# A change to a kernel

A Trainium2 kernel in raw Bass. Each change is traced through the code before it is run; then its result is given, and at the end why.

## The inputs

From the reference program:

~~~python
D_MODEL = 2048
BATCH = 1
SEQ = 256
DEPTH = 2
N_MIXERS = 2
N_POOL_LAYERS = (DEPTH + 1) // 2
N_ATTN_LAYERS = DEPTH // 2
EPS = 1e-6
POOL_WINDOWS = (2, 4, 8, 16)
N_POOL_GROUPS = 4
POOL_GROUP_DIM = D_MODEL // N_POOL_GROUPS
POOL_IN = 2 * D_MODEL
N_HEADS = 16
HEAD_DIM = D_MODEL // N_HEADS
ATTN_WIDTH = N_HEADS * HEAD_DIM
ROT_DIM = HEAD_DIM // 4
IDX_HEADS = 16
IDX_DIM = 64
IDX_ROT = IDX_DIM // 4
ROPE_THETA = 500000.0
TOP_K_MAX = 256
Q_BLOCK = 128
ATTN_SPLITS = (ATTN_WIDTH, 2 * ATTN_WIDTH, 3 * ATTN_WIDTH, 4 * ATTN_WIDTH,
               4 * ATTN_WIDTH + IDX_HEADS * IDX_DIM,
               4 * ATTN_WIDTH + IDX_HEADS * IDX_DIM + IDX_DIM)
ATTN_IN = 4 * ATTN_WIDTH + IDX_HEADS * IDX_DIM + IDX_DIM + IDX_HEADS
DEPTH_2 = 1
M_HEADS = 4
M_HEAD_DIM = 256
M_WIDTH = M_HEADS * M_HEAD_DIM
M_CHUNK = 128
CONV_WIDTH = 4
A_HEADS = 8
A_HEAD_DIM = 128
A_WIDTH = A_HEADS * A_HEAD_DIM
MOBA_BLOCK = 256
MOBA_TOPK = 3
ROPE_THETA_2 = 10000.0
D_FF = 4 * D_MODEL
def setup_inputs(seed=0):
    out = dict(first_inputs(seed))
    for name, value in second_inputs(seed + 1).items():
        if name != "x":
            out[name + "_2"] = value
    return out
def setup_inputs(seed=0):
    import zlib
    import numpy as np
    out = dict(_drawn_inputs(seed))
    spreads = {}
    factors = {'norm_g': 4.995, 'conv_b_2': 8.0, 'i_bias_2': 64.0}
    for name, (base, spread) in spreads.items():
        noise = np.random.default_rng([zlib.crc32(name.encode()), seed]).standard_normal(out[name].shape)
        drawn = base * np.exp(spread * noise) if base else spread * noise
        out[name] = __import__('jax').numpy.asarray(drawn.astype(out[name].dtype))
    for name, factor in factors.items():
        out[name] = (out[name] * factor).astype(out[name].dtype)
    return out
~~~

## The kernel

This version passes the check below. Parts that the changes do not touch are left out, as marked.

~~~python
from contextlib import ExitStack, contextmanager
import concourse.bass as bass
import numpy as np
from concourse import mybir
F32 = mybir.dt.float32
F32R = mybir.dt.float32r
I32 = mybir.dt.int32
ALU = mybir.AluOpType
ACT = mybir.ActivationFunctionType
P = 128
S = 256
NT = S // P
D = 2048
KC = D // P
NBLK = 512
KPC = 2
CPB = KC // KPC
RAW = 8
SPL = 4
AHEAD = 3
EPS = 1e-6
HD = 128
CAUS = P + S
# ... lines 24 to 34 left out
C_ID, C_TRI, C_CUM, C_ONE, C_FRQ = 0, 128, 512, 640, 768
FRQ1, FRQI, FRQ2 = 16, 8, 64
C_ALL = C_FRQ + FRQ1 + FRQI + FRQ2
PHASES = {}
def _plan():
# ... lines 40 to 45 left out
    ):
        PHASES[name] = (b, a, blocks)
# ... lines 48 to 53 stand in the diff
    for name, jobs, split in (
        ("norm0", 4, True), ("pool_v", 4, True), ("group", 4, True), ("norm1", 4, True), ("idx_q", 2, False),
# ... lines 56 to 59 left out
        JOBS[name], SPLITS[name] = n, s
# ... lines 61 to 71 left out
class Chain:
    def __init__(self, eng, sem):
        self.eng, self.sem, self.n, self.off = eng, sem, 0, 0
# ... lines 75 to 79 left out
    def loop(self, first, last, per):
        start = self.n
        with self.eng.Fori(first, last) as b:
            self.off = (b - first) * per if per else 0
            yield b
        assert self.n - start == per, f"{self.n - start} steps, not {per}"
        self.n, self.off = start + per * (last - first), 0
# ... lines 87 to 93 stand in the diff
        def sem(name):
            return ctx.enter_context(nc.semaphore(name))
# ... lines 96 to 100 left out
        XA, XB = (xa_hi, xa_lo), (xb_hi, xb_lo)
        T = sb("T", [P, 4, 2 * D])
        stage = sb("stage", [P, NT, NBLK])
        tmp = sb("tmp", [P, 4, S])
        wide = sb("wide", [P, D])
        probs_t = sb("probs_t", [P, 2, CAUS])
# ... lines 107 to 113 stand in the diff
        csil = sb("csil", [P, KC])
        scl = sb("scl", [P, 2, KC])
# ... lines 116 to 126 left out
        ps = ctx.enter_context(nc.psum_tensor("ps", [P, 8, 512], F32))
        ident, tri, cum = con[:, C_ID:C_ID + P], con[:, C_TRI:C_TRI + CAUS], con[:, C_CUM:C_CUM + P]
        ones, freqs = con[:, C_ONE:C_ONE + P], con[:, C_FRQ:C_ALL]
        def tok(i, cols=D, at=0):
            return T[:, i, at:at + NT * cols].rearrange("p (t n) -> p t n", t=NT)
        def feat(i, n=KC):
            return T[:, i, 0:n * S].rearrange("p (f t) -> p f t", t=S)
        T0, T1, T2, T3 = (tok(i) for i in range(4))
# ... lines 135 to 141 stand in the diff
        m_v, m_o = T1[:, :, 0:1024], T1[:, :, 1024:2048]
        m_num = T[:, 2, 0:2048].rearrange("p (h t n) -> p h t n", h=M_HEADS, t=NT)
        a_v = tok(3, 1024)
        probs = tmp[:].rearrange("p f t -> p (f t)")[:, 0:2 * CAUS].rearrange("p (b n) -> p b n", b=2)
# ... lines 146 to 152 left out
        C_, G0, G1, PSC, MIXP, FFNP, CVB, MLN = (vec1[:, 16 * i:16 * i + 16] for i in range(8))
        def job_bank(n):
            return n % 2 * 2 + 4 if isinstance(n, int) else 4
        landed = [sem(f"landed{i}") for i in range(RAW)]
        hi_ready, lo_ready, w_used = sem("hi_ready"), sem("lo_ready"), sem("w_used")
        acc_free = sem("acc_free")
# ... lines 159 to 172 stand in the diff
        sc_ready, relu_ready, sc_used = sem("sc_ready"), sem("relu_ready"), sem("sc_used")
        lg_ready, masked, exp_ready = sem("lg_ready"), sem("masked"), sem("exp_ready")
        pt_ready, pt_copied, pv_ready, o_done = sem("pt_ready"), sem("pt_copied"), sem("pv_ready"), sem("o_done")
        conv_in, conv_done = sem("conv_in"), sem("conv_done")
# ... lines 177 to 192 left out
        up = plain(w_up_2[0], 0)
        SOURCES = {
            "pool_v": plain(pool_w_in[0], 0), "pool_gate": plain(pool_w_in[0], D), "group": src_group,
            "pool_out": plain(pool_w_out[0], 0), "idx_q": plain(attn_w_in[0], IDX_COL),
            "idx_kw": narrow(attn_w_in[0], IDX_COL + 1024, 80), "qk": plain(attn_w_in[0], 0),
            "v": plain(attn_w_in[0], 2 * D), "gate": plain(attn_w_in[0], 3 * D), "attn_out": plain(attn_w_out[0], 0),
            "m_qk": plain(w_in_2[0], 0), "m_v": plain(w_in_2[0], 2048), "m_o": plain(w_in_2[0], 3072),
# ... lines 200 to 203 left out
        FB, FA, _ = PHASES["ffn"]
# ... lines 205 to 223 stand in the diff
                (0, 64, 16, norm_mix_pre_2[0]), (0, 80, 16, norm_ffn_pre_2[0]), (0, 96, 16, conv_b_2[0]),
                (0, 112, 8, mlstm_norm_2[0]), (1, 0, 16, conv_w_2[0, 0]), (1, 16, 16, conv_w_2[0, 1]),
                (1, 32, 16, conv_w_2[0, 2]), (1, 48, 16, conv_w_2[0, 3]),
            ):
                sp.dma_start(stage[row:row + n, v, 0:P], src.rearrange("(r n) -> r n", n=P)).then_inc(vec_landed, 16)
            with nc.allow_non_contiguous_dma(reason="a position to a partition"):
                for i, pos in enumerate((positions, positions_2)):
# ... lines 231 to 259 stand in the diff
                load_phase(name)
# ... lines 261 to 265 left out
                load_phase(name)
# ... lines 267 to 279 stand in the diff
            with sp.Fori(0, 3) as i:
# ... lines 281 to 288 left out
            sp.wait_ge(out_stored, 16 * NT)
        @block.gpsimd
        def _(pool):
            def tokens(dram):
# ... lines 293 to 306 stand in the diff
            pool.wait_ge(combined, 8)
            widen(final_g.rearrange("(a n) -> a n", a=1))
            pool.wait_ge(res_done, 1)
            pool.dma_start(tokens(resid[1]), T0[:]).then_inc(res_stored, 16)
# ... lines 311 to 318 left out
        def _(act):
# ... lines 320 to 329 left out
            def split(n, s, X, g, src):
                act.wait_ge(tp_evac, n + 1)
                nc.scalar.copy(X[0][:, bass.ds(g * 4, 4), :], src).then_inc(xh_ready, 1)
            def blk(B, hooks=None, last=False):
                for o in range(AHEAD, CPB if last else CPB + AHEAD):
                    hi(B, o)
                    if hooks and o in hooks:
                        hooks[o]()
            def phase(name, each, job=None):
                B0, A0, n = PHASES[name]
                blk(B0)
                each(0, B0, A0)
                if n > 1:
                    with act.Fori(1, n) as b:
                        blk(b + B0, {6: lambda: job(b - 1)} if job else None)
                        each(b, b + B0, b + A0)
                if job:
                    job(n - 1)
            def splits(name, X):
# ... lines 349 to 360 left out
            act.wait_ge(vec_done, 1)
# ... lines 362 to 379 stand in the diff
                hi(0, o)
            def pool_v(b, B, A):
                act.wait_ge(tp_ready, b + JOBS["pool_v"])
# ... lines 383 to 388 stand in the diff
            for o in range(AHEAD, CPB + AHEAD):
# ... lines 390 to 399 left out
                def each(b, B, A):
                    act.wait_ge(tp_ready, job)
                    act.wait_ge(combined, b + COMBINED[name])
                    evac(stage[:], A, B * CPB + CPB)
# ... lines 404 to 408 left out
            def to_stage(name, norm=None, cols=NBLK):
                def each(b, B, A):
                    act.wait_ge(tp_ready, b + JOBS[name])
                    if norm:
                        act.wait_ge(x_ready, SPLITS[norm] + 4)
                    evac(stage[:, :, 0:cols], A, B * CPB + CPB, cols=cols)
                return each
# ... lines 416 to 418 left out
            for h in range(IDX_HEADS):
# ... lines 420 to 422 left out
                nc.scalar.activation(probs[:, h % 2, :], ps[:, 4 + h % 4, 0:CAUS], ACT.Relu).then_inc(relu_ready, 1)
            phase("qk", to_stage("qk"))
# ... lines 425 to 430 stand in the diff
                if i >= 2 or h >= DSA_HEADS:
                    act.wait_ge(pv_ready, h - 1)
                nc.scalar.copy(probs_t[:, i % 2, :], ps[:, 6 + i % 2, 0:CAUS]).then_inc(pt_copied, 1)
# ... lines 434 to 455 left out
            def conv_silu(b):
                act.wait_ge(conv_in, b + 1)
                nc.scalar.activation(feat(0)[:, bass.ds(b * 4, 4), :], tmp[:], ACT.Silu).then_inc(conv_done, 1)
            act.wait_ge(res_stored, 32)
            phase("m_qk", to_stage("m_qk", "norm2"), conv_silu)
            phase("m_v", lambda b, B, A: evac(m_v[:, :, bass.ds(b * NBLK, NBLK)], A, B * CPB + CPB))
            phase("m_o", lambda b, B, A: evac(m_o[:, :, bass.ds(b * NBLK, NBLK)], A, B * CPB + CPB, ACT.Sigmoid))
            B0, A0, _ = PHASES["m_if"]
            blk(B0)
            act.wait_ge(tp_ready, JOBS["m_qk"] + 4)
# ... lines 466 to 495 left out
            def branch(b, first=False):
                B, A = b + B0, b * 2 + A0
# ... lines 498 to 517 left out
            def up(e, half, B, A, after=None):
                for h in range(2):
                    def mid():
                        split(e * 2 + (J + h - 1), e * 2 + (X0 + h - 1), XB, (2 * half + h - 1) % 4, tmp[:])
                    blk(B + h, {6: mid} if h == 1 or after == "up" else None)
                    act.wait_ge(tp_ready, e * 2 + (J + h))
                    if after == "norm":
                        act.wait_ge(x_ready, X0)
                    elif after is None:
                        act.wait_ge(combined, e * 4 + (C0 - 4))
                    evac(stage[:], A + h, (B + h) * CPB + CPB, ACT.Relu)
# ... lines 529 to 553 left out
        def _(dve):
            step = Chain(dve, dve_step)
            tt, ts, stt = nc.vector.tensor_tensor, nc.vector.tensor_scalar, nc.vector.scalar_tensor_tensor
            def lo(B, o):
# ... lines 558 to 578 stand in the diff
            def leave(n, dst, scale=None, shift=None, bank=None):
                dve.wait_ge(tp_ready, n + 1)
                p0 = job_bank(n) if bank is None else bank
                src = ps[:, p0:p0 + 2, :].rearrange("p b (f t) -> p (b f) t", t=S)
# ... lines 583 to 595 left out
                def out(b):
                    leave(b + JOBS[name], tmp[:], None if scale is None else scale[:, bass.ds(b * 4, 4)])
# ... lines 598 to 612 left out
            def norm_jobs(name, X, scale, shift=None):
                bufs = (tmp[:], stage_f)
                for g in range(5):
                    if g < 4:
                        leave(JOBS[name] + g, bufs[g % 2], scale[:, 4 * g:4 * g + 4],
# ... lines 618 to 639 stand in the diff
            ang, turns = (tmp[:].rearrange("p f t -> p (f t)")[:, k * 512:k * 512 + NT * 88]
# ... lines 641 to 653 left out
            dve.sem_inc(sin_in, 1)
            dve.wait_ge(vec_tp, 1)
            step(nc.vector.tensor_copy(vec1[:, 0:120], ps[:, 4, 0:120]))
# ... lines 657 to 694 stand in the diff
                lo(B0, o)
# ... lines 696 to 703 left out
            for g in (2, 3):
                out(g)
                low(g)
# ... lines 707 to 733 stand in the diff
            dve.wait_ge(tp_ready, n + 1)
            nc.vector.tensor_copy(ki_t, ps[:, 4 + n % 2 * 2, 0:S]).then_inc(tp_evac, 1)
            step(nc.vector.tensor_copy(score, tri))
            for h in range(IDX_HEADS):
# ... lines 738 to 741 left out
                dve.sem_inc(sc_used, 1)
            def carry():
# ... lines 744 to 750 stand in the diff
                    carry()
                    step(nc.vector.match_replace(score[:, a:z], best[:, t, :], score[:, a:z], TAKEN))
# ... lines 753 to 759 stand in the diff
            phase("v")
            phase("gate")
            def attention(h0, e0, heads, name, g0, mask, gate):
                for i in range(heads + 4):
# ... lines 764 to 778 left out
                    if 2 <= i < heads + 2:
# ... lines 780 to 791 left out
                        dve.sem_inc(o_done, 1)
                        if j % 4 == 3:
                            dve.sem_inc(staged, 1)
            dve.wait_ge(acc_free, PHASES["gate"][1] + 4)
# ... lines 796 to 822 stand in the diff
            blk(B0)
            dve.wait_ge(acc_free, A0 + 1)
# ... lines 825 to 882 left out
            for n in range(2):
# ... lines 884 to 891 left out
                dve.sem_inc(staged, 1)
                leave(JOBS["mlstm"] + n, x_tmp, MLN[:, 4 * n:4 * n + 4], bank=2)
# ... lines 894 to 904 stand in the diff
            phase("g_a")
            B0, A0, n = PHASES["branch"]
            out, low = outs("branch", XB)
            def branch(b, first=False):
                B, A = b + B0, b * 2 + A0
# ... lines 910 to 925 left out
            out(3)
# ... lines 927 to 933 stand in the diff
                step(tt(T3[:, t, :], T3[:, t, :], T2[:, t, :], ALU.add))
            dve.sem_inc(res_done, 1)
# ... lines 936 to 940 left out
            def up(e, half, B, A, after=None):
                for h in range(2):
                    hooks = None
                    if h == 1 or after == "up":
                        j, g = e * 2 + (h - 1), (2 * half + h - 1) % 4
                        hooks = {5: lambda: leave(j + J, tmp[:]), 6: lambda: low_part(j + X0, XB, g, tmp[:])}
                    blk(B + h, hooks)
                    dve.wait_ge(acc_free, A + (h + 1))
                    tt(stage[:], stage[:], stage[:], ALU.mult).then_inc(staged, 1)
# ... lines 950 to 966 left out
            with step.loop(0, 3, 0) as i:
                up(i * 2 + 2, 0, i * 8 + (FB + 6), i * 12 + (FA + 8))
                dn(i * 2 + 1, 1, i * 8 + (FB + 8), i * 12 + (FA + 10))
                up(i * 2 + 3, 1, i * 8 + (FB + 10), i * 12 + (FA + 14))
# ... lines 971 to 977 stand in the diff
        @block.tensor
        def _(pe):
            mm = nc.tensor.matmul
# ... lines 981 to 992 left out
            def blk(B, A, X, free, mid=None, cols=NBLK):
                if free:
                    pe.wait_ge(acc_free, A - 1)
                for j in range(CPB):
                    chunk(B, j, X, KPC * j, A, j == 0, j == CPB - 1, cols)
                    if j == 3 and mid:
                        mid()
            def phase(name, X, job=None, cols=NBLK):
                B0, A0, n = PHASES[name]
                blk(B0, A0, X, A0 >= 2, cols=cols)
                if n > 1:
                    if A0 < 2:
                        blk(1 + B0, 1 + A0, X, False, (lambda: job(0)) if job else None)
                    with pe.Fori(2 if A0 < 2 else 1, n) as b:
                        blk(b + B0, b + A0, X, True, (lambda: job(b - 1)) if job else None)
                if job:
                    job(n - 1)
            def job(n, src, ready, value, bank=None):
                pe.wait_ge(ready, value)
                if bank is not None or not isinstance(n, int):
                    pe.wait_ge(tp_evac, n)
                elif n >= 2:
                    pe.wait_ge(tp_evac, n - 1)
                p0 = job_bank(n) if bank is None else bank
                for f in range(4):
                    for t in range(NT):
                        at = f % 2 * S + t * P
                        ins = nc.tensor.transpose(ps[:, p0 + f // 2, at:at + P], src[:, t, f * P:(f + 1) * P], ident)
                ins.then_inc(tp_ready, 1)
            def stage_job(name):
                return lambda b: job(b + JOBS[name], stage, staged, b + (STAGED[name] + 1))
            def norm_jobs(name, i, src):
                for g in range(4):
                    job(JOBS[name] + g, src[:, :, g * NBLK:(g + 1) * NBLK], xn_ready, i + 1)
            pe.wait_ge(vec_landed, 16 * 12)
            pe.wait_ge(in_landed, 16 * 5)
# ... lines 1029 to 1048 stand in the diff
                pe.wait_ge(acc_free, b + (PHASES["pool_v"][1] + 1))
                pe.wait_ge(tp_evac, n)
                p0 = job_bank(n)
                for f in range(4):
                    for u in range(NT):
                        ins = mm(ps[:, p0 + f // 2, f % 2 * S:f % 2 * S + S],
                                 stage[:, u, f * P:(f + 1) * P], amat[:, bass.ds(b, 1), u, :].rearrange("p a t -> p (a t)"),
# ... lines 1056 to 1065 stand in the diff
            for j in range(CPB):
                if j % 2 == 0:
                    pe.wait_ge(acc_free, A0 + j // 2 - 1)
                chunk(B0, j, XB, KPC * j, A0 + j // 2, j % 2 == 0, j % 2 == 1)
                if j in (5, 7):
                    group_job((j - 5) // 2)
            group_job(2)
# ... lines 1073 to 1078 stand in the diff
            phase("idx_kw", XB, cols=80)
            n = JOBS["idx_kw"]
# ... lines 1081 to 1086 left out
            for h in range(IDX_HEADS):
                if h >= 4:
                    pe.wait_ge(relu_ready, h - 3)
                rows = slice(h % 2 * 64, h % 2 * 64 + 64)
                for t, (a, z) in enumerate(((0, P), (P, CAUS))):
                    ins = mm(ps[:, 4 + h % 4, a:z], qi_t[rows, h // 2, t * P:(t + 1) * P], ki_t[rows, 0:z - a],
                             start=True, stop=True)
                ins.then_inc(sc_ready, 1)
# ... lines 1095 to 1100 stand in the diff
                    if i < heads:
                        h = h0 + i
# ... lines 1103 to 1177 left out
            def branch(b, first=False):
                for half in range(2):
                    A = b * 2 + (A0 + half)
# ... lines 1181 to 1195 left out
            def up(e, B, A, after=None):
                for h in range(2):
                    blk(B + h, A + h, XA, True, (lambda: ffn_job(e * 2 + (h - 1))) if h == 1 or after == "up" else None)
# ... lines 1199 to 1231 left out
    col = C_FRQ
    for theta, width, half in ((500000.0, 32, FRQ1), (500000.0, 16, FRQI), (10000.0, 128, FRQ2)):
# ... lines 1234 to 1243 left out
def kernel(**inputs):
# ... lines 1245 to 1247 left out
    arrays, args = {}, {}
    for name in _INS:
        a = np.ascontiguousarray(inputs[name])
        arrays[f"in_{name}"] = a
        args[name] = nc.dram_tensor(f"in_{name}", a.shape, mybir.dt.from_np(a.dtype), kind="ExternalInput").ap()
# ... lines 1253 to 1259 stand in the diff
    r = run_bass_kernel_spmd(nc, [arrays], core_ids=[0])
    return r.results[0]["out"]
~~~

## The check

Each version is built for the chip and then run in the instruction-level simulator with its race detector on. The run must end, and the outputs must be finite and agree with the reference within bounds. A version can fail by a data race, a semaphore race, a deadlock, NaN or inf, wrong values, a read of memory that it has not written, or a refusal by the build. The simulator fills memory that was never written with NaN and refuses most reads of bytes that still belong to an earlier tile. The race detector takes semaphore waits and drains, with what follows from them, as order. Queue order serves between TensorE's matmuls and transposes, except in the row-tile case below; on another engine it does not order a compute instruction's write after an earlier compute instruction's read, whatever the distance. It also counts as data races, when nothing orders them, two engines on one PSUM bank and 32-partition quadrant, reads included; two matmuls from different row tiles of one tiling mode into one bank and quadrant; and two Pool instructions in which different Q7 cores both read or both write the same 16 partitions, the cores being counted from each operand's start partition. A wait on an engine's compute instruction covers its earlier compute instructions. Most reads of SBUF or PSUM bytes last written under another tensor's name are refused, padding included.

## Change 1, to the kernel above

~~~diff
--- before.py
+++ after.py
@@ -48,6 +48,8 @@
         b, a = b + blocks, a + accs
     return b
 N_BLOCKS = _plan()
+RIDERS = {"pool_v": 2, "pool_gate": 3, "pool_out": 4, "v": 5}
+RIDE = {u: 2 * KC + 2 * KC * (u - 2) for u in RIDERS.values()}
 JOBS, SPLITS = {}, {}
 def _jobs():
     n = s = 0
@@ -87,7 +89,7 @@
 def build(nc, x, c, positions, norm_g, mod_w, mod_b, pool_w_in, pool_w_grp, pool_scale, pool_w_out, attn_w_in,
           attn_w_out, final_g, positions_2, norm_mix_pre_2, w_in_2, conv_w_2, conv_b_2, i_bias_2, f_bias_2,
           mlstm_norm_2, w_branch_m_2, w_branch_a_2, w_out_2, norm_mix_post_2, norm_ffn_pre_2, w_up_2, w_down_2,
-          norm_ffn_post_2, consts, windows, mod_rows, resid, out):
+          norm_ffn_post_2, consts, windows, gate_row, resid, out):
     with ExitStack() as ctx:
         def sb(name, shape, dt=F32):
             return ctx.enter_context(nc.sbuf_tensor(name, shape, dt))
@@ -107,7 +109,7 @@
         con = sb("con", [P, C_ALL])
         pick = sb("pick", [P, CAUS])
         vec1, vec2 = sb("vec1", [P, P]), sb("vec2", [P, P])
-        vec3 = sb("vec3", [P, 64])
+        vec3 = sb("vec3", [P, 2 * KC])
         rot = sb("rot", [P, 2, NT, FRQ1 + FRQI + FRQ2])
         posi = sb("posi", [P, 2, NT], I32)
         posf = sb("posf", [P, 2, NT])
@@ -135,7 +137,9 @@
         qk_t = T[:, 0:2, :].rearrange("p a (f t) -> p (a f) t", t=S)
         amat = T[:, 2, 0:4 * NT * S].rearrange("p (g u t) -> p g u t", g=4, u=NT)
         mod_raw = T[:, 1:3, :].rearrange("p a (s n) -> p (a s) n", n=D)
-        mod_acc = T[:, 3, :].rearrange("p (a n) -> p a n", a=2)
+        sum_first = T[:, 3, :].rearrange("p (a n) -> p a n", a=2)
+        mod_acc = [sum_first[:, 0], sum_first[:, 1], T[:, 0, 0:D], T[:, 0, D:2 * D], T[:, 0, 0:D], wide[:]]
+        ride_raw = T[:, 3, :].rearrange("p (s n) -> p s n", s=4)
         qi_t = feat(3, 8)
         ki_t = T[:, 3, 2048:2048 + S]
         score = T[:, 3, 2560:2560 + CAUS]
@@ -159,14 +163,15 @@
         staged, combined = sem("staged"), sem("combined")
         tp_ready, tp_evac, xh_ready, x_ready = sem("tp_ready"), sem("tp_evac"), sem("xh_ready"), sem("x_ready")
         dve_step, act_step = sem("dve_step"), sem("act_step")
-        in_landed, vec_landed, amat_landed = sem("in_landed"), sem("vec_landed"), sem("amat_landed")
+        in_landed, x_landed, vec_landed, amat_landed = sem("in_landed"), sem("x_landed"), sem("vec_landed"), sem("amat_landed")
         vec_tp, vec_done = sem("vec_tp"), sem("vec_done")
         csil_ready, sin_in, rot_ready = sem("csil_ready"), sem("sin_in"), sem("rot_ready")
         mod_landed = [sem(f"mod_landed{i}") for i in range(4)]
+        ride_landed = [sem(f"ride_landed{i}") for i in range(4)]
         mod_used, acc_zero, bias_landed = sem("mod_used"), sem("acc_zero"), sem("bias_landed")
-        mod_sum, row_ready, row_stored = sem("mod_sum"), sem("row_ready"), sem("row_stored")
-        rows_back, sq_done, ms_ready, root_ready, xn_ready = (
-            sem("rows_back"), sem("sq_done"), sem("ms_ready"), sem("root_ready"), sem("xn_ready"))
+        mod_sum, sum_taken, row_ready, row_stored = sem("mod_sum"), sem("sum_taken"), sem("row_ready"), sem("row_stored")
+        sq_done, ms_ready, root_ready, xn_ready = (
+            sem("sq_done"), sem("ms_ready"), sem("root_ready"), sem("xn_ready"))
         wide_landed, wide_used = sem("wide_landed"), sem("wide_used")
         res_landed, res_stored, res_done = sem("res_landed"), sem("res_stored"), sem("res_done")
         scl_ready, picked = sem("scl_ready"), sem("picked")
@@ -205,19 +210,23 @@
         block = ctx.enter_context(nc.Block())
         @block.sync
         def _(sp):
-            def load(src, name_b, b, j, B, first=False, cols=NBLK):
+            def load(src, b, j, B, first=False, cols=NBLK):
                 if not first:
                     sp.wait_ge(lo_ready, B * CPB + (j + 1 - RAW))
                 sp.dma_start(raw[:, j, :, 0:cols], src(b, j)).then_inc(landed[j], 16)
             def load_phase(name, cols=NBLK):
                 B0, _, n = PHASES[name]
-                src = SOURCES[name]
+                src, u = SOURCES[name], RIDERS.get(name)
                 for j in range(CPB):
-                    load(src, name, 0, j, B0, first=B0 == 0, cols=cols)
+                    load(src, 0, j, B0, first=B0 == 0, cols=cols)
+                    if u:
+                        ride(u, 0, j, first=u == 2 and j < 4)
                 if n > 1:
                     with sp.Fori(1, n) as b:
                         for j in range(CPB):
-                            load(src, name, b, j, b + B0, cols=cols)
+                            load(src, b, j, b + B0, cols=cols)
+                            if u:
+                                ride(u, b, j)
             sp.dma_start(con[:], consts).then_inc(in_landed, 16)
             for v, row, n, src in (
                 (0, 0, 16, c[0]), (0, 16, 16, norm_g[0]), (0, 32, 16, norm_g[1]), (0, 48, 16, pool_scale[0]),
@@ -231,29 +240,21 @@
                     sp.dma_start(posi[:, i, :], pos[0].rearrange("(t p) -> p t", p=P)).then_inc(in_landed, 16)
             for i, bias in enumerate((i_bias_2, f_bias_2)):
                 sp.dma_start(ifb[:, 4 * i:4 * i + 4], bias[0:1, :].to_broadcast([P, 4])).then_inc(in_landed, 16)
-            mw = mod_w.rearrange("i (k p) (u n) -> p i u k n", p=P, n=D)
-            mb = mod_b.rearrange("i (u n) -> (i u) n", n=D)
-            def third(u, first=False):
-                sp.wait_ge(acc_zero, u + 1)
-                sp.dma_start(mod_acc[0:1, bass.ds(u % 2, 1), :], mb[bass.ds(u, 1), :].unsqueeze(1)
-                             ).then_inc(bias_landed, 16)
+            sp.dma_start(T0[:], x[0].rearrange("(t p) n -> p t n", p=P)).then_inc(x_landed, 16)
+            mws = [mod_w[i].rearrange("(k p) (u n) -> p u k n", p=P, n=D) for i in range(2)]
+            for u in range(2):
                 for k in range(KC):
-                    if not (first and k < 4):
-                        sp.wait_ge(mod_used, u * KC + (k - 3))
-                    sp.dma_start(mod_raw[:, k % 4:k % 4 + 1, :], mw[:, bass.ds(u // 3, 1), bass.ds(u % 3, 1), k, :]
-                                 .rearrange("p a b n -> p (a b) n")).then_inc(mod_landed[k % 4], 16)
-            third(0, first=True)
-            with sp.Fori(1, 6) as u:
-                third(u)
-            sp.dma_start(T0[:], x[0].rearrange("(t p) n -> p t n", p=P)).then_inc(in_landed, 16)
-            for i in range(2):
-                for u in range(2):
-                    sp.wait_ge(row_stored, 16 * 6)
-                    row = 32 * i + 16 * u
-                    sp.dma_start(stage[row:row + 16, 0, 128:256], mod_rows[3 * i + u].rearrange("(r n) -> r n", n=P)
-                                 ).then_inc(rows_back, 16)
-            sp.wait_ge(mod_used, 6 * KC)
-            sp.dma_start(amat[:], windows).then_inc(amat_landed, 16)
+                    if u or k >= 4:
+                        sp.wait_ge(mod_used, u * KC + k - 3)
+                    sp.dma_start(mod_raw[:, k % 4, :], mws[0][:, u, k, :]).then_inc(mod_landed[k % 4], 16)
+            def ride(u, b, j, first=False):
+                if not first:
+                    sp.wait_ge(mod_used, b * CPB + (RIDE[u] + j - 3))
+                sp.dma_start(ride_raw[:, j % 4:j % 4 + 1, :],
+                             mws[u // 3][:, u % 3, bass.ds(b * 4 + j // 2, 1), j % 2 * 1024:j % 2 * 1024 + 1024]
+                             ).then_inc(ride_landed[j % 4], 16)
+            sp.wait_ge(xn_ready, 1)
+            sp.wait_ge(scl_ready, 1)
             load_phase("pool_v")
             load_phase("pool_gate")
             for name in ("group", "pool_out", "idx_q"):
@@ -267,13 +268,13 @@
             def ffn_up(e, B, first=False):
                 for h in range(2):
                     for j in range(CPB):
-                        load(lambda b, j: up(e * 2 + h, j), "", 0, j, B + h)
+                        load(lambda b, j: up(e * 2 + h, j), 0, j, B + h)
             def ffn_down(e, B):
                 for h in range(2):
                     for j in range(CPB):
                         load(lambda b, j: down[:, bass.ds(e, 1), KPC * (j % 4):KPC * (j % 4) + KPC,
                                                NBLK * (2 * h + j // 4):NBLK * (2 * h + j // 4) + NBLK]
-                             .rearrange("p e k n -> p (e k) n"), "", 0, j, B + h)
+                             .rearrange("p e k n -> p (e k) n"), 0, j, B + h)
             ffn_up(0, FB)
             ffn_up(1, FB + 2)
             ffn_down(0, FB + 4)
@@ -293,14 +294,24 @@
                 return dram.rearrange("(t p) n -> p t n", p=P)
             def widen(row):
                 pool.dma_start(wide[:], row.to_broadcast([P, D])).then_inc(wide_landed, 16)
+            def bias(u):
+                pool.wait_ge(acc_zero, u + 1)
+                pool.dma_start(mod_acc[u][0:1, :], mod_b[u // 3:u // 3 + 1, u % 3 * D:u % 3 * D + D]
+                               ).then_inc(bias_landed, 16)
+            for u in range(2):
+                bias(u)
+            pool.wait_ge(mod_used, 2 * KC)
+            pool.dma_start(amat[:], windows).then_inc(amat_landed, 16)
+            for u in (2, 3, 4):
+                bias(u)
             pool.wait_ge(tp_ready, JOBS["pool_v"] + 4)
             pool.dma_start(T2[:], tokens(x[0])).then_inc(res_landed, 16)
-            pool.wait_ge(row_stored, 16 * 6)
-            widen(mod_rows[2:3, :])
+            bias(5)
             pool.wait_ge(combined, 4)
             pool.dma_start(tokens(resid[0]), T2[:]).then_inc(res_stored, 16)
             pool.wait_ge(x_ready, SPLITS["attn"] + 4)
-            widen(mod_rows[5:6, :])
+            pool.wait_ge(row_stored, 16)
+            widen(gate_row)
             pool.wait_ge(pv_ready, DSA_HEADS)
             pool.wait_ge(res_stored, 16)
             pool.dma_start(T0[:], tokens(resid[0])).then_inc(res_landed, 16)
@@ -362,18 +373,8 @@
             nc.scalar.activation(csil[:], C_, ACT.Silu).then_inc(csil_ready, 1)
             act.wait_ge(sin_in, 1)
             nc.scalar.activation(rot[:], rot[:], ACT.Sin).then_inc(rot_ready, 1)
-            def row(u):
-                act.wait_ge(mod_sum, u + 1)
-                if not isinstance(u, int):
-                    act.wait_ge(row_stored, u * 16)
-                nc.scalar.copy(wide[0:1, :].rearrange("p (b n) -> p b n", b=4), ps[0:1, 0:4, :]).then_inc(row_ready, 1)
-                act.wait_ge(row_ready, u + 1)
-                act.dma_start(mod_rows[bass.ds(u, 1), :], wide[0:1, :]).then_inc(row_stored, 16)
-            row(0)
-            with act.Fori(1, 6) as u:
-                row(u)
-            act.wait_ge(in_landed, 16 * 6)
-            act.wait_ge(mod_used, 6 * KC)
+            act.wait_ge(x_landed, 16)
+            act.wait_ge(mod_used, 2 * KC)
             squares(0, T0, T1)
             norm_splits("norm0", XA)
             for o in range(AHEAD):
@@ -383,6 +384,8 @@
                 act.wait_ge(x_ready, SPLITS["norm0"] + 4)
                 evac(stage[:], A, B * CPB + CPB)
             phase("pool_v", pool_v, splits("pool_v", XB))
+            act.wait_ge(mod_sum, 3)
+            nc.scalar.copy(wide[:].rearrange("p (b n) -> p b n", b=4), ps[:, 4:8, :]).then_inc(sum_taken, 1)
             phase("pool_gate", lambda b, B, A: evac(T1[:, :, bass.ds(b * NBLK, NBLK)], A, B * CPB + CPB, ACT.Silu))
             B0, A0, _ = PHASES["group"]
             jg, sg = JOBS["group"], SPLITS["group"]
@@ -425,6 +428,10 @@
             act.wait_ge(res_stored, 16)
             phase("v", lambda b, B, A: evac(T2[:, :, bass.ds(b * NBLK, NBLK)], A, B * CPB + CPB))
             act.wait_ge(picked, 1)
+            act.wait_ge(mod_sum, 6)
+            nc.scalar.copy(wide[0:1, :].rearrange("p (b n) -> p b n", b=4), ps[0:1, 4:8, :]).then_inc(row_ready, 1)
+            act.wait_ge(row_ready, 1)
+            act.dma_start(gate_row, wide[0:1, :]).then_inc(row_stored, 16)
             phase("gate", lambda b, B, A: evac(T3[:, :, bass.ds(b * NBLK, NBLK)], A, B * CPB + CPB, ACT.Silu))
             def copy_probs(h, i):
                 act.wait_ge(pt_ready, h + 1)
@@ -558,21 +565,32 @@
                 dve.wait_ge(hi_ready, (B + o // CPB) * CPB + (o % CPB + 1))
                 tt(w_lo[:, o % SPL], raw[:, o % RAW], w_hi[:, o % SPL].bitcast(F32), ALU.subtract
                    ).then_inc(lo_ready, 1)
-            def blk(B, hooks=None, last=False):
+            def blk(B, hooks=None, last=False, ride=None, b=None, ride_to=CPB + AHEAD):
                 for o in range(AHEAD, CPB if last else CPB + AHEAD):
                     lo(B, o)
+                    if ride and o < ride_to:
+                        rider(ride, b, o)
                     if hooks and o in hooks:
                         hooks[o]()
             def phase(name, each=None, out=None, low=None, per=0):
                 B0, A0, n = PHASES[name]
-                blk(B0)
+                u = RIDERS.get(name)
+                if u:
+                    for o in range(AHEAD):
+                        rider(u, 0, o)
+                blk(B0, ride=u, b=0)
                 if each:
                     each(0, A0)
                 if n > 1:
-                    with step.loop(1, n, per) as b:
-                        blk(b + B0, {5: lambda: out(b - 1), 6: lambda: low(b - 1)} if out else None)
+                    hooks = lambda b: {5: lambda: out(b - 1), 6: lambda: low(b - 1)} if out else None
+                    with step.loop(1, n - 1 if u else n, per) as b:
+                        blk(b + B0, hooks(b), ride=u, b=b)
                         if each:
                             each(b, b + A0)
+                    if u:
+                        blk(n - 1 + B0, hooks(n - 1), ride=u, b=n - 1, ride_to=CPB)
+                        if each:
+                            each(n - 1, n - 1 + A0)
                 if out:
                     out(n - 1)
                     low(n - 1)
@@ -618,22 +636,21 @@
                               None if shift is None else shift[:, 4 * g:4 * g + 4])
                     if g:
                         low_part(SPLITS[name] + g - 1, X, g - 1, bufs[(g - 1) % 2])
-            def rotate(src, heads, width, half, i, at):
+            def rotate(src, heads, half, at):
                 v = src.rearrange("p t (h d) -> p t h d", h=heads)
                 n = NT * heads * half
                 ta, tb = (tmp[:].rearrange("p f t -> p (f t)")[:, k * 512:k * 512 + n]
                           .rearrange("p (t h d) -> p t h d", t=NT, h=heads) for k in range(2))
-                for t in range(NT):
-                    x1, x2 = v[:, t, :, 0:half], v[:, t, :, half:2 * half]
-                    cosb, sinb = (rot[:, k, t:t + 1, at:at + half].to_broadcast([P, heads, half]) for k in range(2))
-                    a, b = ta[:, t], tb[:, t]
-                    step(tt(a, x1, cosb, ALU.mult))
-                    step(tt(b, x2, sinb, ALU.mult))
-                    step(tt(a, a, b, ALU.subtract))
-                    step(tt(b, x1, sinb, ALU.mult))
-                    step(tt(x2, x2, cosb, ALU.mult))
-                    step(tt(x2, x2, b, ALU.add))
-                    step(nc.vector.tensor_copy(x1, a))
+                x1, x2 = v[:, :, :, 0:half], v[:, :, :, half:2 * half]
+                cosb, sinb = (rot[:, k, :, at:at + half].unsqueeze(2).to_broadcast([P, NT, heads, half])
+                              for k in range(2))
+                step(tt(ta, x1, cosb, ALU.mult))
+                step(tt(tb, x2, sinb, ALU.mult))
+                step(tt(ta, ta, tb, ALU.subtract))
+                step(tt(tb, x1, sinb, ALU.mult))
+                step(tt(x2, x2, cosb, ALU.mult))
+                step(tt(x2, x2, tb, ALU.add))
+                step(nc.vector.tensor_copy(x1, ta))
             dve.wait_ge(in_landed, 16 * 5)
             step(nc.vector.tensor_copy(posf[:], posi[:]))
             cos, sin = rot[:, 0], rot[:, 1]
@@ -657,38 +674,52 @@
             step(nc.vector.tensor_copy(vec2[:, 0:64], ps[:, 5, 0:64]))
             dve.sem_inc(vec_done, 1)
             def clear(u):
-                if not isinstance(u, int) or u >= 2:
-                    dve.wait_ge(mod_sum, u - 1)
-                zero = tri[:, P:P + 1].unsqueeze(1).to_broadcast([P, 1, D])
-                nc.vector.tensor_copy(mod_acc[:, bass.ds(u % 2, 1), :], zero).then_inc(acc_zero, 1)
-            def third(u):
-                dve.wait_ge(bias_landed, u * 16 + 16)
-                acc = mod_acc[:, bass.ds(u % 2, 1), :]
+                zero = tri[:, P:P + 1].to_broadcast([P, D])
+                nc.vector.tensor_copy(mod_acc[u], zero).then_inc(acc_zero, 1)
+            clear(0)
+            clear(1)
+            dve.wait_ge(csil_ready, 1)
+            for u in range(2):
+                dve.wait_ge(bias_landed, 16 * u + 16)
                 for k in range(KC):
-                    dve.wait_ge(mod_landed[k % 4], u * 64 + (k // 4 + 1) * 16)
-                    stt(acc, mod_raw[:, k % 4:k % 4 + 1, :], csil[:, k:k + 1], acc, ALU.mult, ALU.add
+                    dve.wait_ge(mod_landed[k % 4], 16 * (4 * u + k // 4 + 1))
+                    stt(mod_acc[u], mod_raw[:, k % 4, :], csil[:, k:k + 1], mod_acc[u], ALU.mult, ALU.add
                         ).then_inc(mod_used, 1)
-                    dve.wait_ge(mod_used, u * KC + (k + 1))
-                    if k == 8:
-                        clear(u + 1)
-            clear(0)
-            dve.wait_ge(csil_ready, 1)
-            third(0)
-            with step.loop(1, 6, 0) as u:
-                third(u)
-            dve.wait_ge(vec_tp, 2)
-            step(nc.vector.tensor_copy(vec3[:], ps[:, 4, 0:64]))
-            for i, g in enumerate((G0, G1)):
-                step(ts(scl[:, i, :], vec3[:, 32 * i + 16:32 * i + 32], 1.0, None, ALU.add))
-                step(tt(scl[:, i, :], scl[:, i, :], g, ALU.mult))
+                    dve.wait_ge(mod_used, u * KC + k + 1)
+            def rider(u, b, o):
+                if o == 0 and isinstance(b, int):
+                    dve.wait_ge(bias_landed, 16 * u + 16)
+                c0 = b * CPB + (o % CPB + o // CPB * CPB)
+                at = o % 2 * 1024
+                lap = b * 2 + (2 * KC // 16 * 4 * (u - 2) + o // 4 + 1)
+                dve.wait_ge(ride_landed[o % 4], lap * 16)
+                acc = mod_acc[u][:, at:at + 1024]
+                stt(acc, ride_raw[:, o % 4, :], csil[:, bass.ds(b * 4 + o // 2, 1)], acc, ALU.mult, ALU.add
+                    ).then_inc(mod_used, 1)
+                dve.wait_ge(mod_used, c0 + (RIDE[u] + 1))
+            def shift_scale(i, what, u):
+                dve.wait_ge(mod_sum, u + 1)
+                dst = vec3[:, 16 * i:16 * i + 16] if what == "shift" else scl[:, i, :]
+                step(nc.vector.tensor_copy(dst, ps[:, 6, 0:KC]))
+                if what == "scale":
+                    step(ts(dst, dst, 1.0, None, ALU.add))
+                    step(tt(dst, dst, (G0, G1)[i], ALU.mult))
+                dve.sem_inc(sum_taken, 1)
+            shift_scale(0, "shift", 0)
+            shift_scale(0, "scale", 1)
             dve.sem_inc(scl_ready, 1)
             rstd(0, NT, D)
             normed(T0, T0)
             norm_jobs("norm0", XA, scl[:, 0, :], vec3[:, 0:16])
+            clear(2)
+            clear(3)
             for o in range(AHEAD):
                 lo(0, o)
             phase("pool_v", None, *outs("pool_v", XB))
+            dve.wait_ge(mod_sum, 3)
+            clear(4)
             phase("pool_gate")
+            shift_scale(1, "shift", 3)
             B0, A0, _ = PHASES["group"]
             out, low = outs("group", XA, PSC)
             for o in range(AHEAD, CPB + AHEAD):
@@ -707,27 +738,32 @@
             def add_residual(name, k, dst):
                 def each(b, A):
                     dve.wait_ge(acc_free, A + 1)
-                    dve.wait_ge(wide_landed, 16 * k)
+                    if k == 1:
+                        dve.wait_ge(sum_taken, 3)
+                    else:
+                        dve.wait_ge(wide_landed, 16)
                     dve.wait_ge(res_landed, 16 * k)
                     cols = bass.ds(b * NBLK, NBLK)
                     step(tt(stage[:], stage[:], wide[:, cols].unsqueeze(1).to_broadcast([P, NT, NBLK]), ALU.mult))
                     tt(dst[:, :, cols], dst[:, :, cols], stage[:], ALU.add).then_inc(combined, 1)
                 return each
             phase("pool_out", add_residual("pool_out", 1, T2), per=1)
+            shift_scale(1, "scale", 4)
+            clear(5)
             rstd(1, NT, D)
             normed(T0, T2)
-            norm_jobs("norm1", XB, scl[:, 1, :], vec3[:, 32:48])
+            norm_jobs("norm1", XB, scl[:, 1, :], vec3[:, 16:32])
             def index_q(b, A):
                 dve.wait_ge(acc_free, A + 1)
-                rotate(stage[:], 8, 64, FRQI, 0, FRQ1)
+                rotate(stage[:], 8, FRQI, FRQ1)
                 dve.sem_inc(staged, 1)
             n0 = JOBS["idx_q"]
             phase("idx_q", index_q, lambda b: leave(b + n0, qi_t[:, bass.ds(b * 4, 4), :]), lambda b: None,
-                  per=14)
+                  per=7)
             B0, A0, _ = PHASES["idx_kw"]
             blk(B0)
             dve.wait_ge(acc_free, A0 + 1)
-            rotate(stage[:, :, 0:64], 1, 64, FRQI, 0, FRQ1)
+            rotate(stage[:, :, 0:64], 1, FRQI, FRQ1)
             step(ts(idx_w[:], stage[:, :, 64:80], IDX_HEADS ** -0.5 * 64 ** -0.5, None, ALU.mult))
             nc.vector.tensor_copy(stage[:, :, 64:128], stage[:, :, 0:64]).then_inc(staged, 1)
             n = JOBS["idx_kw"]
@@ -744,7 +780,7 @@
                 nc.vector.tensor_copy(small[:, 10, 0:1], posf[:, 0, 0:1])
             def query_key(b, A):
                 dve.wait_ge(acc_free, A + 1)
-                rotate(stage[:], 4, HD, FRQ1, 0, 0)
+                rotate(stage[:], 4, FRQ1, 0)
                 for t, (a, z) in enumerate(((0, P), (P, CAUS))):
                     carry()
                     step(nc.vector.max(best[:, t, :], score[:, a:z]))
@@ -753,7 +789,7 @@
                 dve.sem_inc(staged, 1)
             n1 = JOBS["qk"]
             phase("qk", query_key, lambda b: leave(b + n1, qk_t[:, bass.ds(b * 4, 4), :]), lambda b: None,
-                  per=18)
+                  per=11)
             step(ts(score, score, 0.5 * (TAKEN + FAR), UNPICKED, ALU.is_gt, ALU.mult))
             step(tt(pick[:], score, tri, ALU.add))
             dve.sem_inc(picked, 1)
@@ -796,27 +832,35 @@
             attention(0, 0, DSA_HEADS, "attn", 0, pick[:], T3)
             phase("attn_out", add_residual("attn_out", 2, T0), per=1)
             rstd(2, NT, D)
-            dve.wait_ge(wide_landed, 48)
+            dve.wait_ge(wide_landed, 32)
             for t in range(NT):
                 step(stt(T0[:, t, :], T0[:, t, :], rs[:, t:t + 1], wide[:], ALU.mult, ALU.mult))
             dve.sem_inc(res_done, 1)
             rstd(3, NT, D)
             normed(T1, T0)
             norm_jobs("norm2", XB, MIXP)
-            def conv(b):
-                dve.wait_ge(tp_ready, b + (JOBS["m_qk"] + 1))
+            def conv(b, f):
+                if f == 0:
+                    dve.wait_ge(tp_ready, b + (JOBS["m_qk"] + 1))
                 p0 = job_bank(b + JOBS["m_qk"])
-                u = ps[:, p0:p0 + 2, :].rearrange("p b (f t) -> p (b f) t", t=S)
-                for f in range(4):
-                    col = b * 4 + f
-                    w = [vec2[:, bass.ds(col + 16 * k, 1)] for k in range(4)]
-                    step(ts(tmp[:, f, :], u[:, f, :], w[3], CVB[:, bass.ds(col, 1)], ALU.mult, ALU.add))
-                    for k in range(3):
-                        lag = 3 - k
-                        step(stt(tmp[:, f, lag:S], u[:, f, 0:S - lag], w[k], tmp[:, f, lag:S], ALU.mult, ALU.add))
-                dve.sem_inc(tp_evac, 1)
-                dve.sem_inc(conv_in, 1)
-            phase("m_qk", None, conv, lambda b: dve.wait_ge(conv_done, b + 1), per=16)
+                u = ps[:, p0 + f // 2, f % 2 * S:f % 2 * S + S]
+                col = b * 4 + f
+                w = [vec2[:, bass.ds(col + 16 * k, 1)] for k in range(4)]
+                step(ts(tmp[:, f, :], u, w[3], CVB[:, bass.ds(col, 1)], ALU.mult, ALU.add))
+                for k in range(3):
+                    lag = 3 - k
+                    step(stt(tmp[:, f, lag:S], u[:, 0:S - lag], w[k], tmp[:, f, lag:S], ALU.mult, ALU.add))
+                if f == 3:
+                    dve.sem_inc(tp_evac, 1)
+                    dve.sem_inc(conv_in, 1)
+            B0, A0, n = PHASES["m_qk"]
+            blk(B0)
+            with step.loop(1, n, 16) as b:
+                dve.wait_ge(conv_done, b - 1)
+                blk(b + B0, {5 + f: (lambda f=f: conv(b - 1, f)) for f in range(4)})
+            dve.wait_ge(conv_done, 3)
+            for f in range(4):
+                conv(3, f)
             phase("m_v")
             phase("m_o")
             B0, A0, _ = PHASES["m_if"]
@@ -894,11 +938,11 @@
                 low_part(SPLITS["mlstm"] + n, XA, n, x_tmp)
             def rotary_full(b, A):
                 dve.wait_ge(acc_free, A + 1)
-                rotate(stage[:], 4, HD, FRQ2, 1, FRQ1 + FRQI)
+                rotate(stage[:], 4, FRQ2, FRQ1 + FRQI)
                 dve.sem_inc(staged, 1)
             n2 = JOBS["a_qk"]
             phase("a_qk", rotary_full, lambda b: leave(b + n2, feat(2)[:, bass.ds(b * 4, 4), :]), lambda b: None,
-                  per=14)
+                  per=7)
             phase("a_v")
             attention(DSA_HEADS + M_HEADS, DSA_HEADS, MOBA_HEADS, "moba", 2, tri, None)
             phase("g_m")
@@ -927,7 +971,7 @@
             low(3)
             phase("mix_out")
             rstd(5, NT, D)
-            dve.wait_ge(wide_landed, 64)
+            dve.wait_ge(wide_landed, 48)
             dve.wait_ge(res_landed, 48)
             for t in range(NT):
                 step(stt(T2[:, t, :], T2[:, t, :], rs[:, t:t + 1], wide[:], ALU.mult, ALU.mult))
@@ -971,7 +1015,7 @@
                 dn(i * 2 + 2, 0, i * 8 + (FB + 12), i * 12 + (FA + 16))
             dn(7, 1, FB + 30, FA + 44, last=True)
             rstd(7, NT, D)
-            dve.wait_ge(wide_landed, 80)
+            dve.wait_ge(wide_landed, 64)
             for t in range(NT):
                 step(stt(T1[:, t, :], T1[:, t, :], rs[:, t:t + 1], wide[:], ALU.mult, ALU.mult))
                 tt(T1[:, t, :], T1[:, t, :], T3[:, t, :], ALU.add).then_inc(out_done, 1)
@@ -1029,20 +1073,21 @@
             nc.tensor.transpose(ps[:, 4, 0:120], stage[0:120, 0, 0:P], ident[0:120, 0:120])
             nc.tensor.transpose(ps[:, 5, 0:64], stage[0:64, 1, 0:P], ident[0:64, 0:64]).then_inc(vec_tp, 1)
             def total(u):
-                pe.wait_ge(mod_used, u * KC + KC)
-                if not isinstance(u, int):
-                    pe.wait_ge(row_ready, u)
+                pe.wait_ge(mod_used, RIDE[u] + 2 * KC if u >= 2 else KC * (u + 1))
+                if u:
+                    pe.wait_ge(sum_taken, u)
+                for f in range(KC):
+                    ins = mm(ps[:, 6, f:f + 1], mod_acc[u][:, f * P:(f + 1) * P], ones[:, 0:1], start=True, stop=True)
+                ins.then_inc(mod_sum, 1)
+            def total_gate(u, rows):
+                pe.wait_ge(mod_used, RIDE[u] + 2 * KC)
                 for q in range(4):
-                    ins = mm(ps[0:1, q:q + 1, :], ones[:, 0:1],
-                             mod_acc[:, bass.ds(u % 2, 1), q * NBLK:(q + 1) * NBLK], start=True, stop=True)
+                    ins = mm(ps[0:rows, 4 + q, :], ones[:, 0:rows], mod_acc[u][:, q * NBLK:(q + 1) * NBLK],
+                             start=True, stop=True)
                 ins.then_inc(mod_sum, 1)
             total(0)
-            with pe.Fori(1, 6) as u:
-                total(u)
-            pe.wait_ge(rows_back, 64)
-            pe.wait_ge(vec_done, 1)
-            nc.tensor.transpose(ps[:, 4, 0:64], stage[0:64, 0, P:2 * P], ident[0:64, 0:64]).then_inc(vec_tp, 1)
-            pe.wait_ge(scl_ready, 1)
+            total(1)
+            pe.wait_ge(sum_taken, 2)
             norm_jobs("norm0", 0, T0)
             def pool(b):
                 n = b + JOBS["pool_v"]
@@ -1056,10 +1101,13 @@
                                  start=u == 0, stop=u == NT - 1)
                 ins.then_inc(tp_ready, 1)
             pe.wait_ge(x_ready, SPLITS["norm0"] + 4)
-            pe.wait_ge(row_ready, 6)
             pe.wait_ge(amat_landed, 16)
             phase("pool_v", XA, pool)
+            pe.wait_ge(tp_evac, JOBS["pool_v"] + 4)
+            total_gate(2, P)
             phase("pool_gate", XA)
+            total(3)
+            pe.wait_ge(sum_taken, 4)
             B0, A0, _ = PHASES["group"]
             pe.wait_ge(x_ready, SPLITS["pool_v"] + 4)
             group_job = stage_job("group")
@@ -1073,6 +1121,9 @@
             group_job(3)
             pe.wait_ge(x_ready, SPLITS["group"] + 4)
             phase("pool_out", XA)
+            pe.wait_ge(tp_evac, JOBS["group"] + 4)
+            total(4)
+            pe.wait_ge(sum_taken, 5)
             norm_jobs("norm1", 1, T0)
             pe.wait_ge(x_ready, SPLITS["norm1"] + 4)
             phase("idx_q", XB, stage_job("idx_q"))
@@ -1095,6 +1146,8 @@
             pe.wait_ge(relu_ready, IDX_HEADS)
             phase("qk", XB, stage_job("qk"))
             phase("v", XB)
+            pe.wait_ge(tp_evac, JOBS["qk"] + 8)
+            total_gate(5, 1)
             phase("gate", XB)
             def attention(h0, e0, heads, name, q, k, v, ready, value, rows_of=1, width=HD):
                 for i in range(heads + 3):
@@ -1253,7 +1306,7 @@
     for name, a in zip(("consts", "windows"), shape_constants()):
         arrays[f"in_{name}"] = a
         args[name] = nc.dram_tensor(f"in_{name}", a.shape, F32, kind="ExternalInput").ap()
-    args["mod_rows"] = nc.dram_tensor("mod_rows", (6, D), F32).ap()
+    args["gate_row"] = nc.dram_tensor("gate_row", (1, D), F32).ap()
     args["resid"] = nc.dram_tensor("resid", (2, S, D), F32).ap()
     args["out"] = nc.dram_tensor("out", (1, S, D), F32, kind="ExternalOutput").ap()
     build(nc, **args)
~~~

### Trace

1. The diff, hunk by hunk.
 - `RIDERS` and `RIDE`: units 2, 3, 4, 5 ride on pool_v, pool_gate, pool_out, v, with bases 32, 64, 96, 128 on `mod_used`.
 - `build` arguments and `vec3`: `gate_row` replaces `mod_rows`; vec3 becomes [P, 32].
 - Views: `mod_acc` is a list over T[:,3], T[:,0] and `wide`; `ride_raw` is all of T[:,3] in four slots of 1024 columns.
 - Semaphores: `x_landed`, `ride_landed[4]`, `sum_taken` are new; `rows_back` goes.
 - SP queue: x, then units 0 and 1 into `mod_raw`, then rides interleaved with the weight loads.
 - Pool queue: bias DMAs, amat, one `widen` less.
 - ACT: the row loop goes; it copies banks 4-7 to `wide` for units 2 and 5.
 - DVE: `rider`, `clear`, `shift_scale`; the last rider block leaves its loop; `rotate` handles both t at once; `conv` is spread over hooks.
 - PE: `total` into bank 6, `total_gate` into banks 4-7.
 - `wide_landed` waits fall by 16 each; the DRAM tensor is renamed.

2. Units 0 and 1. SP waits `mod_used >= u * KC + k - 3`. For u=0, k=4 this is 1, the first use of slot 0; for u=1, k=15 it is 28, the use of k=11. DVE waits `16 * (4 * u + k // 4 + 1)`: 16 at first, 128 at the last. Each slot has at most one DMA in flight, so the increments cannot mix. Bias waits 16 and 32 belong to DMAs on one semaphore. Could both be in flight at the wait for 16? `clear(0)` and `clear(1)` come back to back, and `bias(0)`, `bias(1)` are issued without a wait on `bias_landed` between them. The Trainium skill's DMA page warns that two DMAs in flight on one semaphore can fill a count early. Each bias moves one contiguous row issued from GpSimd, so a wait for 16 can be met by increments of both. This is a possible semaphore race.

3. Bias pair again: `bias(2)` and `bias(3)` follow `clear(2)`, `clear(3)` back to back, with waits of 48 and 64. The same form appears. The skill says SWDGE posts increments from all 16 engines whatever the shape, so partial counts can mix in principle. The finding depends on how far the check models partial increments. The kernel's own `vec_landed` and `in_landed` streams wait only for totals (`16 * 12`, `16 * 5`), so they do not exercise this. It stays open as a lesser suspicion.

4. Rider arithmetic. `ride(u, b, j)` waits `b * 8 + RIDE[u] + j - 3`; the use four chunks earlier raises the count to exactly that. DVE waits `lap * 16` with lap = 2b + 8(u-2) + o//4 + 1. For u=2, b=0, o=0 lap is 1; for u=3, b=0, o=0 it is 9; for u=5, b=3, o=7 it is 6+24+2 = 32. Each unit gives 8 laps per slot. Chunks: 3 before `blk(B0)`, 8 in each of the blocks 0, 1, 2, then 5 in the last: 32. The counts close.

5. The peeled last block. On DVE `out(2)` now gets an int, so `leave` uses `job_bank(2 + JOBS["pool_v"])`. JOBS["pool_v"] is 4, after norm0's 4 jobs, so n=6 gives bank 4. PE's job(2) runs in `pe.Fori(2, n)` with a register n, which also gives bank 4. The banks agree. In pool_out, `each` makes one step in the loop, matching per=1, and one after it on the plain counter.

6. Memory of the accumulators. mod_acc[2] and [3] lie in T0. `clear(2)` follows `norm_jobs("norm0")`, whose `leave` waits `tp_ready` of all four jobs, so PE has read T0. mod_acc[4] reuses T0 after `dve.wait_ge(mod_sum, 3)`. `normed(T0, T2)` follows `shift_scale(1, "scale", 4)`, which waits mod_sum 5. mod_acc[5] is `wide`, cleared after pool_out's stepped reads. These close.

7. First rides into T3. `ride_raw` covers mod_acc[0] and [1]. SP waits `scl_ready >= 1`, which follows mod_sum 2 through both `shift_scale` calls, so PE's reads are over. Closed by `sp.wait_ge(scl_ready, 1)`.

8. Last rides into T3, unit 5 on "v". What else lives there? `score = T[:, 3, 2560:2560 + CAUS]` is columns 2560-2943. Slot 2 of `ride_raw` is columns 2048-3071, so it covers `score` entirely. `score` is read and written by DVE in each `query_key`: `nc.vector.max(best[:, t, :], score[:, a:z])`, `match_replace(score[:, a:z], ...)`, then `step(ts(score, score, ...))` and `tt(pick[:], score, tri, ALU.add)` after phase "qk". Only then does DVE enter `phase("v")`.
 Does SP wait for that? For `ride(5, 0, 2)` the waits are: `load(src, 0, 2, B0)` on `lo_ready >= B0*8 + 3 - 8`, that is B0*8 - 5; and `mod_used >= 128 + 2 - 3 = 127`.

9. The values. mod_used is 128 already at the end of pool_out, so 127 is met long before. lo_ready reaches B0*8 - 5 when chunk 2 of the last qk block has been split. DVE makes `lo(B, o)` for o = 3 to 10, so that chunk is o=10 of the next-to-last qk block. After it DVE still has to run `query_key` of that block, the last block and its `query_key`, and the threshold step on `score`. All those accesses come after the only increments that the DMA waits for. Rides 0 and 1 ahead of it wait for mod_used 125 and 126 and for lower lo_ready values, so they hold nothing back.

10. Does another wait cover it? The printed SP lines wait on `xn_ready` and `scl_ready` before pool_v only. `picked` is incremented after the pick and is waited on in print by ACT. SP's lines 261 to 265 are left out and untouched by the diff. `load_phase` itself, printed in full, has no wait for `score`. Queue order on DVE says nothing about an SP DMA. So 1024 columns of mod_w can land on `score` while it is being searched: a write unordered with reads and writes.

11. Remaining places. The gate total for unit 5 uses banks 4-7 after `tp_evac` of qk+8; ACT copies them before the gate evacuations, which `acc_free` passes on to PE. `rotate` has 7 steps per call, and 7 + 4 = 11 agrees with qk's per=11. For `conv`, 4 values of `f` with 4 steps each give 16, as in the loop; its tmp writes follow `conv_done >= b - 1`. `wide_landed` is one DMA behind everywhere: 16, 32, 48, 64.

12. Weighing. The bias pairs of steps 2 and 3 are possible faults, dependent on partial increments. The overlap of `ride_raw` slot 2 with `score` follows from printed addresses and counts, and the missing order holds on every schedule. The forecast is a data race in SBUF between SP's ride DMA for "v" and DVE's work on `score`, with wrong selections behind it.

Verdict before the run: it fails with a data race (chance of passing: 8 in 100).

### Result

The version failed with a semaphore race.

~~~text
SemaphoreRace: DVE (I-5594) waits for semaphore $139 bias_landed >= 16, which can be met by Pool (I-2554) (incremented it to 16) and also by Pool (I-2556) (incremented it to 32): on hardware the wait may pass after either.
~~~

## Trying a fix

Steps 2 and 3 found this: DVE's `bias_landed >= 16` belongs to `bias(0)`, Pool's I-2554; I-2556 is `bias(1)`, whose increment to 32 is ordered after neither. Each bias must await its predecessor. Also mended: step 9's `score` overlap, and DVE's `conv` hooks 7 and 8 against ACT's hook 6.

~~~diff
--- before.py
+++ after.py
@@ -221,4 +221,6 @@
                     load(src, 0, j, B0, first=B0 == 0, cols=cols)
                     if u:
+                        if name == "v" and j == 2:
+                            sp.wait_ge(picked, 1)
                         ride(u, 0, j, first=u == 2 and j < 4)
                 if n > 1:
@@ -297,4 +299,6 @@
             def bias(u):
                 pool.wait_ge(acc_zero, u + 1)
+                if u:
+                    pool.wait_ge(bias_landed, 16 * u)
                 pool.dma_start(mod_acc[u][0:1, :], mod_b[u // 3:u // 3 + 1, u % 3 * D:u % 3 * D + D]
                                ).then_inc(bias_landed, 16)
@@ -347,5 +351,5 @@
                     if hooks and o in hooks:
                         hooks[o]()
-            def phase(name, each, job=None):
+            def phase(name, each, job=None, at=6):
                 B0, A0, n = PHASES[name]
                 blk(B0)
@@ -353,5 +357,5 @@
                 if n > 1:
                     with act.Fori(1, n) as b:
-                        blk(b + B0, {6: lambda: job(b - 1)} if job else None)
+                        blk(b + B0, {at: lambda: job(b - 1)} if job else None)
                         each(b, b + B0, b + A0)
                 if job:
@@ -465,5 +469,5 @@
                 nc.scalar.activation(feat(0)[:, bass.ds(b * 4, 4), :], tmp[:], ACT.Silu).then_inc(conv_done, 1)
             act.wait_ge(res_stored, 32)
-            phase("m_qk", to_stage("m_qk", "norm2"), conv_silu)
+            phase("m_qk", to_stage("m_qk", "norm2"), conv_silu, at=8)
             phase("m_v", lambda b, B, A: evac(m_v[:, :, bass.ds(b * NBLK, NBLK)], A, B * CPB + CPB))
             phase("m_o", lambda b, B, A: evac(m_o[:, :, bass.ds(b * NBLK, NBLK)], A, B * CPB + CPB, ACT.Sigmoid))
~~~

Each bias increment now follows those the earlier wait counts. `picked` guards slot 2 only after v's loads 0 to 2 are issued, which the last qk block needs, so no cycle forms. ACT gives `hi(B, 8)` before awaiting `conv_in`, so DVE reaches its fourth `conv` hook. Left-out scratch uses of T0 or `tmp`, and left-out waits in `hi`, remain the main risk. Chance of passing: 72 in 100.

The patched version failed with a data race.

~~~text
RaceCondition: Single-core race (core 0)
WRITE(wide) without proper synchronization with prior op READ(wide) that updates row_stored to 16, but this WRITE only waited on row_stored >= 0. The prior op is SDMA packets on HWDGE queue of Activation (qActDynamicHW) engines 0 (#0 on engine 0).
Prior Instruction I-3377 : ACT DMACopy wait:S[row_ready]>=1 out=[dt.float32@gate_row_set:[[2048, 1], [1, 2048]]] in=[dt.float32@wide_set:[[2048, 1], [1, 2048]]] queue=qActDynamicHW mode=Copy oob_is_err=True cce_op=AluOpType.bypass single_packet=False ant_dge_precooked=True  update:S[row_stored]+=16
Current Instruction I-7316 : DVE TensorCopy wait:S[tp_ready]>=28 out=[dt.float32@wide_set:[[2048, 128], [1, 1024]]] in=[dt.float32@ps_set+1024:[[4096, 128], [1, 1024]]]  update:S[tp_evac]++1
~~~

### A second try, on top of the first

The first fault is gone, and one that it hid shows. I-3377 is ACT's `act.dma_start(gate_row, wide[0:1, :])`, which reads `wide` and raises `row_stored` to 16. I-7316 is a DVE copy from PSUM into 1024 columns of `wide`, with `tp_evac` raised: likely a `leave` in the left-out part of `attention`. Counting jobs 4, 4, 4, 4, 2, 1 and 8 gives 27 before attention, so `tp_ready >= 28` is its first output job. The old row stores ended before `norm0`; the change moved this one to just before ACT's gate phase. Only Pool waits for `row_stored`, ahead of `widen`; the matmuls that lead DVE on do not cover a DMA's read. DVE must wait for 16 before attention. After `phase("gate")` one wait covers every later copy, and all gate chunks are already split.

~~~diff
--- before.py
+++ after.py
@@ -800,4 +800,5 @@
             phase("v")
             phase("gate")
+            dve.wait_ge(row_stored, 16)
             def attention(h0, e0, heads, name, g0, mask, gate):
                 for i in range(heads + 4):
~~~

`row_stored` rises once, from a DMA that ACT issues before its gate blocks, after `picked` and `mod_sum` 6, neither of which needs DVE past phase v, so the wait must end and order the read before the scratch write. Pool's later `widen` keeps its own wait. The remaining risk is in later code not yet reached: the respread `conv` and the two-token `rotate` for `a_qk`. Chance of passing: 77 in 100.

The patched version passed the check.

The pass confirms the version as a whole; no run tested the `picked` wait or `at=8` alone, and it was not run on a chip. The patch cures both reported races. "Each bias must await its predecessor" is false for units 2 and 5, whose clears already follow the previous bias wait. That the copy is a `leave` in `attention` was a guess at left-out lines. Given up: v's loads from chunk 3 onward also wait for `picked`.

## Why change 1 failed

A wait may be met only by the increments that it counts, unless a later one is ordered after the wait or after those counted. The old code kept this: `clear(u + 1)` ran at `k == 8`, after the bias wait of unit u, and `third(u + 1)` needed that clear. Units 3 and 4 broke the rule like unit 1, since `clear(3)` and `clear(4)` precede the waits for 48 and 64.

A chip is exposed too. The Trainium skill's DMA page says engines finish independently and two in-flight DMAs sharing a semaphore can fill a count early. DVE could then update row 0 of `mod_acc[0]` before the bias lands. Not run.

The second fault has another rule: an engine's write over a DMA's source has to be ordered after that DMA's completion. Before the change, `pe.wait_ge(rows_back, 64)` ahead of `norm0` supplied that, because SP had first waited for all six row stores.

The trace in hindsight. Step 2 found the exact pair, but step 3 demoted it: "The finding depends on how far the check models partial increments." That was assumed. Nothing orders the two completions, so whole increments of 16 suffice, and the check explicitly lists semaphore races. Comparing with totals such as `16 * 12` was beside the point, since the wait for 16 is below the total of 32. Step 3 also missed unit 4.

Step 12 ranked it as merely possible, below the `score` overlap. Yet unit 0's wait comes before any pool_v work, far earlier than "v", and its ambiguity holds from the printed order of `clear(0)`, `clear(1)` and the wait.

Step 6 closed `wide` after checking only its clearing. It did not follow the later DMA that reads the gate row out of `wide`, nor ask which engine reuses the buffer next. The second run showed that race.

The `score` overlap of steps 8 to 10 recounts correctly, with one doubt: lines 261 to 265 are left out. No run showed it. The patched version makes SP wait for `picked` before the ride into slot 2.

Step 11 passed `conv` after checking only its step count and its writes to `tmp`, and missed a deadlock. In the failing version ACT runs `conv_silu(b - 1)` at its hook 6 and waits there for `conv_in`. DVE raises `conv_in` only after `conv(b - 1, 3)` at its hook 8, and to get there `lo(B, 7)` must wait for the `hi_ready` of chunk 7, which ACT makes only after hook 6. The patched version moves ACT's hook with `at=8`. No run showed this deadlock: the only run of the respread `conv` with ACT's hook at 6 reported the semaphore race, and the first patch already had `at=8`. It follows from the printed hooks and waits, if ACT's `hi`, which is left out, raises `hi_ready` once for each chunk.

To carry over. When a change lets several DMAs on one semaphore be issued ahead, check for every intermediate wait that the next DMA cannot be issued before that wait's own DMA has landed. Rank such a race by where its wait stands in the program, not below a later memory overlap. When a change moves a DMA that reads a buffer, find the buffer's next writer and its wait for that DMA.
